# A change to a kernel

A Trainium2 kernel in Tile. Each change is traced through the code before it is run; then its result is given, and at the end why.

## The inputs

From the reference program:

~~~python
D_MODEL = 1024
BATCH = 1
SEQ = 1024
DEPTH = 1
DEC_BATCH = 8
DEC_SEQ = 1
PAST_LEN = 8192
PAGE_SIZE = 128
MIX_WIDTH = 2 * D_MODEL
CONV_CH = MIX_WIDTH // 2
CONV_GROUPS = 16
SHORT_CONV_W = 3
SSM_CH = MIX_WIDTH - CONV_CH
SSM_HEAD_DIM = 64
SSM_HEADS = SSM_CH // SSM_HEAD_DIM
SSM_GROUPS = 2
SSM_STATE = 128
SSM_CONV_W = 4
SSM_CHUNK = 128
XBC_CH = SSM_CH + 2 * SSM_GROUPS * SSM_STATE
IN_COLS = 3 * CONV_CH + SSM_CH + XBC_CH + SSM_HEADS
D_FF = 4 * D_MODEL
ALPHA = (2 * DEPTH) ** 0.25
BETA = (8 * DEPTH) ** -0.25
LN_EPS = 1e-5
RMS_EPS = 1e-5
kernel_name = 'hymba_style_shortconv_mamba2_deepnorm_adaln_step'
_first_inputs = setup_inputs
_narrow_inputs = setup_inputs
~~~

The reference program's inputs, by name, type and shape:

~~~text
x_prompt: float32 [1, 1024, 1024]
x_sample: float32 [8, 1, 1024]
state_conv: float32 [1, 8, 2, 1024]
state_ssm_conv: float32 [1, 8, 3, 1536]
state_ssm: float32 [1, 8, 16, 64, 128]
c_prompt: float32 [1, 1024]
c_sample: float32 [8, 1024]
w_ada: float32 [1, 1024, 6144]
b_ada: float32 [1, 6144]
w_in: float32 [1, 1024, 5648]
conv_w: float32 [1, 3, 1024]
conv_norm_w: float32 [1, 1024]
ssm_conv_w: float32 [1, 4, 1536]
ssm_conv_b: float32 [1, 1536]
dt_bias: float32 [1, 16]
a_log: float32 [1, 16]
d_skip: float32 [1, 16]
ssm_norm_w: float32 [1, 1024]
w_out: float32 [1, 2048, 1024]
ln1_g: float32 [1, 1024]
ln1_b: float32 [1, 1024]
w_up: float32 [1, 1024, 4096]
w_down: float32 [1, 4096, 1024]
ln2_g: float32 [1, 1024]
ln2_b: float32 [1, 1024]
~~~

## The kernel

This version passes the check below. Lines that stand in the diff are not repeated here, as marked.

~~~python
from contextlib import ExitStack
import numpy as np
import concourse.bacc as bacc
import concourse.bass as bass
import concourse.tile as tile
from concourse import mybir
from concourse.bass_utils import run_bass_kernel_spmd
F32 = mybir.dt.float32
F32R = mybir.dt.float32r
AF = mybir.ActivationFunctionType
ALU = mybir.AluOpType
PSUM = bass.MemoryType.PSUM
DRAM = bass.MemoryType.DRAM
P = 128
D = 1024
TP = 1024
NS = 8
T = TP + NS
NB = 3
BW = T // NB
KD = D // P
HEADS = 16
HD = 64
NST = 128
DFF = 4096
EPS = 1e-5
ALPHA = 2.0 ** 0.25
V_CONVW = 0
V_CNORM = V_CONVW + 24
V_SCW = V_CNORM + 8
V_SCB = V_SCW + 48
V_DSK = V_SCB + 12
V_SNORM = V_DSK + 8
V_G1 = V_SNORM + 8
V_B1 = V_G1 + 8
V_G2 = V_B1 + 8
V_B2 = V_G2 + 8
# ... lines 38 to 44 stand in the diff
def blk(ap, lo, hi):
    return ap[:, lo * BW:hi * BW].rearrange("p (b n) -> p b n", n=BW)
def build(tc, ctx, a):
    nc = tc.nc
    dma = nc.sync.dma_start
    act = nc.scalar.activation
    ts = nc.vector.tensor_scalar
    tt = nc.vector.tensor_tensor
    stt = nc.vector.scalar_tensor_tensor
    mm = nc.tensor.matmul
# ... lines 55 to 61 stand in the diff
        uid[0] += 1
        return f"{s}_{uid[0]}"
    def slab(tag, dt=F32):
        return sp.tile([P, T], dt, tag=tag, name=nm(tag), bufs=SLOTS.get(tag, 1))
    def tmp(w=T):
# ... lines 67 to 94 stand in the diff
        stt(y, w, 1.5, y, op0=ALU.add, op1=ALU.mult)
    def vc(base, j):
        return vec[:, base + j:base + j + 1]
    def wsplit(src, w=1024, tags=None):
        def part(tag, dt):
            if tags is None:
                return sp.tile([P, w], dt, tag=tag, name=nm(tag), bufs=2)
            tag = tags["raw whi wlo".split().index(tag)]
            return sp.tile([P, w], dt, tag=tag, name=nm(tag), bufs=SLOTS.get(tag, 1))
        raw = part("raw", F32)
        dma(raw, src)
        hi = part("whi", F32R)
        nc.scalar.copy(hi, raw)
        lo = part("wlo", F32R)
        tt(lo, raw, hi, op=ALU.subtract)
        return hi, lo
    order = [("win", m) for m in [40, 41, 42, 43] + list(range(32, 40))]
    for j in range(8):
        order += [("win", 8 + j), ("win", 16 + j), ("win", j)]
    order += [("win", 24 + j) for j in range(8)]
    order += [("wout", 0, m) for m in range(8)]
    resident = {}
    for b in range(NB):
        for m in range(8):
            if b and m % 2 == 0:
                continue
            order.append(("wout", 1, m) + ((("raw", f"S{m}", f"S{m + 1}"),) if m % 2 == 0 else ()))
    for f in range(NFA):
        order += [("wup", 4 * f + i) for i in range(4)] + [("wda", f, mp) for mp in range(4)]
    spare = [f"U{i}" for i in range(8, 14)] + ["C0", "C1", "C2", "C3", "G", "G"]
    for f in range(NFB):
        order += [("wup", 4 * NFA + 6 * f + i) for i in range(6)]
        for m in range(8):
            tags = ("raw", spare[2 * m - 4], spare[2 * m - 3])
            order.append(("wdb", f, m) + ((tags,) if f == NFB - 1 and m > 1 else ()))
    ahead = []
    def prefetch():
        if order:
            name, *ix = order.pop(0)
            tags = ix.pop() if isinstance(ix[-1], tuple) else None
            src = a[name]
            for i in ix:
                src = src[i]
            ahead.append(((name, *ix), wsplit(src, 768 if name == "wdb" else 1024, tags)))
    def weights(*key):
        if not ahead:
            prefetch()
        got, w = ahead.pop(0)
        assert got == key, (got, key)
        prefetch()
        return w
    def split(src, thi, tlo):
        nc.scalar.copy(thi, src)
        tt(tlo, src, thi, op=ALU.subtract)
    def cols(ap, b):
        return ap[:, b * BW:(b + 1) * BW]
    def term(ps, w, x, i, n, b):
        ko, xh, xl = x
        w_h, w_l = (t[:, ko * P:(ko + 1) * P] for t in w)
        for q, (wt, xt) in enumerate(((w_h, xh), (w_h, xl), (w_l, xh))):
            mm(ps[:, :BW], wt, cols(xt, b), start=(i == 0 and q == 0), stop=(i == n - 1 and q == 2))
    def product(w, ks, evac, blocks=range(NB)):
        for b in blocks:
            ps = psm()
# ... lines 159 to 225 stand in the diff
    sct = const("sct", (P, 8 * NS * 2))
# ... lines 227 to 240 stand in the diff
        nc.gpsimd.memset(t[:, 0:taps - 1], 0.0)
        body = t[:, taps - 1:taps - 1 + T]
        tail = t[:, taps - 1 + T:w].rearrange("p (b k) -> p b k", k=taps)
        return t, w, body, tail
    def convolve(t, w, taps, tail, state, wt, out_p, out_s):
        nc.gpsimd.tensor_copy(tail[:, :, 0:taps - 1], state)
# ... lines 247 to 253 stand in the diff
        nc.gpsimd.tensor_copy(out_s, tail[:, :, 1:taps])
        first = taps - 1 + T
        nc.gpsimd.tensor_copy(r[:, TP:T], r[:, first:first + NS * taps].rearrange("p (b k) -> p b k", k=taps)[:, :, 0]
                              if first + NS * taps <= n else
                              r[:, first:first + (NS - 1) * taps + 1:taps])
        return r
    sst4 = sst.rearrange("p (i b k) -> p i b k", i=12, k=3)
    sct4 = sct.rearrange("p (i b k) -> p i b k", i=8, k=2)
    def xbc(i, dst):
        t, w, body, tail = padded(4)
# ... lines 264 to 288 stand in the diff
    for b in range(NB):
        pd = psm()
        for k in range(KD):
            for q, x in enumerate((uh[k], ul[k])):
                mm(pd[:32, :BW], wds[:, k, :], cols(x, b), start=(k == 0 and q == 0), stop=(k == KD - 1 and q == 1))
# ... lines 294 to 381 stand in the diff
    def hview(ap):
        return ap.rearrange("p (h d) -> p h d", d=HD)
    def ssd_pre(c):
        sl = slice(c * P, (c + 1) * P)
        xg = [sp.tile([P, 2, 512], F32, tag="xg", name=nm("xg"), bufs=2) for _ in range(2)]
        pc = pss()
        for g in range(2):
            mm(pc[:, g * P:(g + 1) * P], bc[g][:, sl], bc[2 + g][:, sl], start=True, stop=True)
        cbm = sp.tile([P, 2, P], F32, tag="cbm", name=nm("cbm"))
        tt(cbm, pc[:, :2 * P].rearrange("p (g s) -> p g s", s=P), tri.unsqueeze(1).to_broadcast([P, 2, P]), op=ALU.mult)
        pb = pss()
        for g in range(2):
            nc.tensor.transpose(pb[:, g * P:(g + 1) * P], bc[g][:, sl], ident)
        bt = sp.tile([P, 2 * P], F32, tag="bt", name=nm("bt"))
        nc.scalar.copy(bt, pb[:, :2 * P])
        Gs = []
        for g in range(2):
            G = sp.tile([P, 8, P], F32, tag="G", name=nm("G"), bufs=2)
            for q in range(2):
# ... lines 401 to 410 stand in the diff
                    mm(o, lowr, dl.rearrange("p h s -> p (h s)"), start=False, stop=True)
                act(G[:, 4 * q:4 * q + 4, :].rearrange("p h s -> p (h s)"), pg, AF.Exp)
            tt(G, G, cbm[:, g].unsqueeze(1).to_broadcast([P, 8, P]), op=ALU.mult)
            px = pss()
            for i in range(4):
                nc.tensor.transpose(px[:, i * P:(i + 1) * P], xs[4 * g + i][:, sl], ident)
            tt(hview(xg[g][:, 0]), hview(px), heads(dt0, c, g), op=ALU.mult)
            tt(hview(xg[g][:, 1]), hview(px), heads(e2, c, g), op=ALU.mult)
            Gs.append(G)
        return xg, bt, Gs
    def ssd_main(c, pre):
        sl = slice(c * P, (c + 1) * P)
        xg, bt, Gs = pre
        yt = sp.tile([P, D], F32, tag="yt", name=nm("yt"))
        for g in range(2):
            gs = slice(g * 512, (g + 1) * 512)
            if c:
                po = pss()
                mm(po, bc[2 + g][:, sl], st[:, gs], start=True, stop=True)
                tt(hview(yt[:, gs]), hview(po), heads(e1, c, g), op=ALU.mult)
            py = pss()
            for h in range(8):
                mm(py[:, h * HD:(h + 1) * HD], Gs[g][:, h, :], xg[g][:, 0, h * HD:(h + 1) * HD], start=True, stop=True)
            if c:
                tt(yt[:, gs], yt[:, gs], py, op=ALU.add)
            else:
                nc.scalar.copy(yt[:, gs], py)
            pst = pss()
            mm(pst, bt[:, g * P:(g + 1) * P], xg[g][:, 1], start=True, stop=True)
            if c:
                tt(hview(st[:, gs]), hview(st[:, gs]), heads(e3, c, g), op=ALU.mult)
# ... lines 442 to 447 stand in the diff
                nc.tensor.transpose(pt[:, i * P:(i + 1) * P], yt[:, g * 512 + i * P:g * 512 + (i + 1) * P], ident)
            for i in range(4):
                x = xs[4 * g + i][:, sl]
                stt(x, x, vc(V_DSK, 4 * g + i), pt[:, i * P:(i + 1) * P], op0=ALU.mult, op1=ALU.add)
    ycd = [dp.tile([P, T], F32, tag=f"ycd{j}", name=f"ycd{j}") for j in range(8)]
    def stat(dst, w, src, n, b0=0, b1=NB):
        for b in range(b0, b1):
            c = slice(b * BW, (b + 1) * BW)
            pn = pss()
            mm(pn[:, :BW], w, src[:, c], start=True, stop=True)
            act(dst[:, c], pn[:, :BW], AF.Identity, bias=eps, scale=1.0 / n)
    def gated(j):
        gc = tmp()
# ... lines 461 to 467 stand in the diff
    def gated_norm(j, y):
        sq = tmp()
# ... lines 470 to 492 stand in the diff
        return [slab(t, F32R) for t in tags]
    kc = []
    def conv_operand(k):
        y = tmp()
        dma(y, ycd[k])
        h, l = pair(early[k] if k < 4 else (f"U{2 * k}", f"U{2 * k + 1}"))
        split(y, h, l)
        kc.append((k, h, l))
    for g in range(2):
        for j in range(4 * g, 4 * g + 4):
            sz = tmp()
            project(24 + j, lambda b, ps: act(cols(sz, b), ps, AF.Silu))
            if 2 <= j < 6:
                conv_operand(j - 2)
            tt(xs[j], xs[j], sz, op=ALU.mult)
            if j % 4 == 0:
                acc = slab("yc")
                act(acc, xs[j], AF.Square)
            else:
                act(sz, xs[j], AF.Square)
                nc.gpsimd.tensor_tensor(acc, acc, sz, op=ALU.add)
        if g:
            for k in range(4, 8):
# ... lines 516 to 526 stand in the diff
        stt(dst[:, lo:hi], ps[:, :hi - lo], mod[:, row + m, 0:1], dst[:, lo:hi], op0=ALU.mult, op1=ALU.add)
        if b == NB - 1:
            gs = sp.tile([P, NS], F32, tag="gs", name=nm("gs"))
            tt(gs, ps[:, hi - lo:], mod[:, row + m, 1:9], op=ALU.mult)
            tt(dst[:, TP:T], dst[:, TP:T], gs, op=ALU.add)
    for m in range(8):
        dma(x1[m], a["xT"][m])
        act(x1[m], x1[m], AF.Copy, scale=ALPHA)
        product(weights("wout", 0, m), kc, lambda b, ps: gate_add(x1[m], ps, M_G1, m, b))
    ks = []
    for k in range(8):
        h, l = pair(("yc", "yc") if k == 0 else early[k - 1] if k < 5 else (f"U{2 * k - 2}", f"U{2 * k - 1}"))
        split(xs[k], h, l)
        ks.append((k, h, l))
    class Norm:
        def __init__(self, x, tags):
            self.x = x
            self.base, self.s, self.q = [slab(t) for t in tags]
        def add(self, m, b0, b1):
# ... lines 546 to 573 stand in the diff
            rsqrt(self.q[:, c], w[:, c], tmp()[:, c])
        def apply(self, m, b0, b1):
            c = slice(b0 * BW, b1 * BW)
            x = self.x[m]
            tt(x[:, c], x[:, c], self.base[:, c], op=ALU.subtract)
            tt(x[:, c], x[:, c], self.q[:, c], op=ALU.mult)
    va = mod[:, M_SC2:M_SC2 + 8, :]
    vb = mod[:, M_SH2:M_SH2 + 8, :]
    vw = tmp(72).rearrange("p (k c) -> p k c", c=9)
    g1b = vec[:, V_G1:V_G1 + 8].unsqueeze(2).to_broadcast([P, 8, 9])
    b1b = vec[:, V_B1:V_B1 + 8].unsqueeze(2).to_broadcast([P, 8, 9])
    tt(vw, va, b1b, op=ALU.mult)
    tt(vb, vb, vw, op=ALU.add)
    tt(va, va, g1b, op=ALU.mult)
    agb = cp.tile([P, 16], F32, tag="agb", name="agb")
    ts(agb, vec[:, V_G1:V_G1 + 16], ALPHA, None, op0=ALU.mult)
    ln1 = Norm(x1, ("st", "U14", "U15"))
    vh = [h for _, h, _ in ks]
    vl = [l for _, _, l in ks]
    def normed(k, b):
        c = slice(b * BW, (b + 1) * BW)
        cpr = slice(b * BW, min((b + 1) * BW, TP))
        ln1.apply(k, b, b + 1)
        v = tmp()
        act(v[:, cpr], x1[k][:, cpr], AF.Identity, scale=va[:, k, 0:1], bias=vb[:, k, 0:1])
        if b == NB - 1:
# ... lines 600 to 605 stand in the diff
        for m in range(8):
            if b == 0 or m % 2:
                wo[m] = weights("wout", 1, m)
            product(wo[m], ks, lambda b, ps: gate_add(x1[m], ps, M_G1, m, b), (b,))
# ... lines 610 to 618 stand in the diff
    def hidden_start(i):
        nonlocal hn
        h, l = pair(ht[hn % len(ht)])
        hn += 1
        r = tmp()
        def evac(b, ps):
            x = cols(r, b)
            act(x, ps, AF.Relu)
            tt(x, x, x, op=ALU.mult)
            split(x, cols(h, b), cols(l, b))
        return weights("wup", i), evac, (h, l)
    def hidden(i):
        w, evac, hl = hidden_start(i)
        product(w, kv, evac)
        return hl
    for f in range(NFA):
        kh = []
        if f == 0:
            two = [hidden_start(i) for i in range(2)]
            for b in range(NB):
                for w, evac, _ in two:
                    product(w, kv, evac, (b,))
            kh = [t[2] for t in two]
        kh += [hidden(4 * f + i) for i in range(len(kh), 4)]
        for mp in range(4):
            w = weights("wda", f, mp)
            for m in (2 * mp, 2 * mp + 1):
                product(w, [(4 * (m % 2) + i, h, l) for i, (h, l) in enumerate(kh)],
                        lambda b, ps: gate_add(x1[m], ps, M_G2, m, b))
    for f in range(NFB):
        kh = [hidden(4 * NFA + 6 * f + i) for i in range(6)]
        kf = [(i, h, l) for i, (h, l) in enumerate(kh)]
        if f < NFB - 1:
            for m in range(8):
                product(weights("wdb", f, m), kf, lambda b, ps: gate_add(x1[m], ps, M_G2, m, b))
            continue
        ln2 = Norm(x1, ("xg", "xg", "yc"))
# ... lines 656 to 662 stand in the diff
            for m in range(8):
                if b == 0:
                    wd.append(weights("wdb", f, m))
                product(wd[m], kf, lambda b, ps: gate_add(x1[m], ps, M_G2, m, b), (b,))
                ln2.add(m, b, b + 1)
                if b:
                    output(m, b - 1)
            ln2.finish(b, b + 1)
        for m in range(8):
            output(m, NB - 1)
_OUT = {
    "o_y": (8, P, T),
    "o_ncp": (P, 8, 2),
    "o_ncs": (P, 8, NS, 2),
    "o_nsp": (P, 12, 3),
    "o_nss": (P, 12, NS, 3),
    "o_st": (P, D),
    "o_ssm": (8, P, NS, NST),
}
def kernel(**inputs):
    g = {k: np.asarray(v) for k, v in inputs.items()}
    c_ = np.ascontiguousarray
    f32 = np.float32
    def cols(v):
        return v.reshape(-1, P).T
    a = {}
    a["xT"] = c_(np.concatenate([g["x_prompt"][0], g["x_sample"][:, 0]], 0).T).reshape(KD, P, T)
    cc = np.concatenate([g["c_prompt"], g["c_sample"]], 0)
    a["cT"] = c_(cc.reshape(9, KD, P).transpose(2, 1, 0)).reshape(P, 72)
    wa = g["w_ada"][0]
    order = []
    for q in range(4):
        order.append(np.concatenate([wa[:, 256 * q:256 * q + 256], wa[:, D + 256 * q:D + 256 * q + 256]], 1))
    for n in range(4, 12):
        order.append(wa[:, 512 * n:512 * n + 512])
    wa = np.stack(order)
    a["wada"] = c_(wa.reshape(12, 4, 2, P, 512).transpose(0, 1, 3, 2, 4)).reshape(12, 4, P, 1024)
    wi = g["w_in"][0]
    a["win"] = c_(wi[:, :44 * P].reshape(KD, P, 44, P).transpose(2, 1, 0, 3)).reshape(44, P, 1024)
    a["wdt"] = c_(wi[:, 44 * P:].reshape(KD, P, 16).transpose(1, 0, 2)).reshape(P, 128)
    a["wout"] = c_(g["w_out"][0].reshape(2, 8, P, 8, P).transpose(0, 3, 2, 1, 4)).reshape(2, 8, P, 1024)
    a["wup"] = c_(g["w_up"][0].reshape(KD, P, 32, P).transpose(2, 1, 0, 3)).reshape(32, P, 1024)
    wd, cut = g["w_down"][0], 4 * NFA * P
    a["wda"] = c_(wd[:cut].reshape(NFA, 4, P, 4, 2, P).transpose(0, 3, 2, 4, 1, 5)).reshape(NFA, 4, P, 1024)
    a["wdb"] = c_(wd[cut:].reshape(NFB, 6, P, 8, P).transpose(0, 3, 2, 1, 4)).reshape(NFB, 8, P, 768)
    a["vec"] = c_(np.concatenate(
        [cols(g["conv_w"][0].reshape(-1)), cols(g["conv_norm_w"][0]), cols(g["ssm_conv_w"][0].reshape(-1)),
         cols(g["ssm_conv_b"][0]), cols(np.repeat(g["d_skip"][0], HD)), cols(g["ssm_norm_w"][0]),
         cols(g["ln1_g"][0]), cols(g["ln1_b"][0]), cols(g["ln2_g"][0]), cols(g["ln2_b"][0]),
         cols(g["b_ada"][0])], 1))
    row = np.concatenate([g["dt_bias"][0], g["a_log"][0]])
    both = np.stack([g["dt_bias"][0], g["a_log"][0]], 1)
    a["dtv"] = c_(np.concatenate([np.broadcast_to(row, (P, 32)), np.tile(both, (8, 1))], 1))
    a["sct"] = c_(g["state_conv"][0].reshape(NS, 2, 8, P).transpose(3, 2, 0, 1)).reshape(P, -1)
    a["sst"] = c_(g["state_ssm_conv"][0].reshape(NS, 3, 12, P).transpose(3, 2, 0, 1)).reshape(P, -1)
    a["ssm"] = c_(g["state_ssm"][0].reshape(NS, 8, P, NST).transpose(1, 2, 0, 3))
    i, j = np.arange(P)[:, None], np.arange(P)[None, :]
    a["tri"] = (i <= j).astype(f32)
    a["low"] = (i > j).astype(f32)
# ... lines 722 to 728 stand in the diff
    for n, s in _OUT.items():
        aps[n] = nc.dram_tensor(n, s, F32, kind="ExternalOutput").ap()
    with tile.TileContext(nc) as tc:
        with ExitStack() as ctx:
            build(tc, ctx, aps)
    r = run_bass_kernel_spmd(nc, [{"in_" + n: v for n, v in a.items()}], core_ids=[0]).results[0]
    y = r["o_y"].reshape(D, T).T
    return (
        c_(y[:TP]).reshape(1, TP, D),
        c_(y[TP:]).reshape(NS, 1, D),
        c_(r["o_ncp"].transpose(2, 1, 0)).reshape(1, 1, 2, D),
        c_(r["o_nsp"].transpose(2, 1, 0)).reshape(1, 1, 3, 12 * P),
        c_(r["o_st"].T).reshape(1, 1, HEADS, HD, NST),
        c_(r["o_ncs"].transpose(2, 3, 1, 0)).reshape(1, NS, 2, D),
        c_(r["o_nss"].transpose(2, 3, 1, 0)).reshape(1, NS, 3, 12 * P),
        c_(r["o_ssm"].transpose(2, 0, 1, 3)).reshape(1, NS, HEADS, HD, NST),
    )
~~~

## The check

Each version is built for the chip and then run in the instruction-level simulator with its race detector on. The run must end, and the outputs must be finite and agree with the reference within bounds. A version can fail by a data race, a semaphore race, a deadlock, NaN or inf, wrong values, a read of memory that it has not written, or a refusal by the build. The simulator fills memory that was never written with NaN and refuses most reads of bytes that still belong to an earlier tile. Tile gives a tile its slot at its first write; tiles of one tag take their slots in the order in which the code first writes them, while other ready work may be reordered; a deadlock over slots is found when the kernel is built.

## Change 1, to the kernel above

~~~diff
--- before.py
+++ after.py
@@ -38,7 +38,7 @@
 V_BADA = V_B2 + 8
 NV = V_BADA + 48
 M_SH1, M_SC1, M_G1, M_SH2, M_SC2, M_G2 = (8 * i for i in range(6))
-MMB = 5
+MMB = 4
 SLOTS = {"raw": 2, "whi": 2, "wlo": 2, "G": 2, "xg": 2, "yc": 2}
 NFB = 2
 NFA = (DFF // P - 6 * NFB) // 4
@@ -55,7 +55,7 @@
     cp = ctx.enter_context(tc.tile_pool(name="cp", bufs=1))
     sp = ctx.enter_context(tc.tile_pool(name="sp", bufs=1))
     pm = ctx.enter_context(tc.tile_pool(name="pm", bufs=MMB, space=PSUM))
-    pq = ctx.enter_context(tc.tile_pool(name="pq", bufs=8 - MMB, space=PSUM))
+    pq = ctx.enter_context(tc.tile_pool(name="pq", bufs=7 - MMB, space=PSUM))
     dp = ctx.enter_context(tc.tile_pool(name="dp", bufs=1, space=DRAM))
     uid = [0]
     def nm(s):
@@ -67,28 +67,36 @@
         return sp.tile([P, w], F32, tag="t", name=nm("t"), bufs=4)
     def psm():
         return pm.tile([P, 512], F32, tag="mm", name=nm("mm"))
+    def psa():
+        return pq.tile([P, 512], F32, tag="ada", name=nm("ada"), bufs=1)
     def pss():
         return pq.tile([P, 512], F32, tag="sm", name=nm("sm"))
     def const(name, shape):
         t = cp.tile(list(shape), F32, tag=name, name=name)
         dma(t, a[name])
         return t
-    cT = const("cT", (P, 72))
+    cT = sp.tile([P, 72], F32, tag="cbm", name="cT")
+    dma(cT, a["cT"])
     vec = const("vec", (P, NV))
-    id9 = const("id9", (18, 9))
+    ident = const("ident", (P, P))
     cs = cp.tile([P, KD, 18], F32R, tag="cs", name="cs")
     cT3 = cT.rearrange("p (k c) -> p k c", c=9)
     nc.scalar.copy(cs[:, :, 0:9], cT3)
     tt(cs[:, :, 9:18], cT3, cs[:, :, 0:9], op=ALU.subtract)
-    bada = cp.tile([P, 48], F32, tag="bada", name="bada")
-    nc.vector.tensor_copy(bada, vec[:, V_BADA:V_BADA + 48])
+    bada = vec[:, V_BADA:V_BADA + 48]
     for t0 in (M_SC1, M_G1, M_SC2, M_G2):
-        lo = t0
-        nc.vector.tensor_scalar_add(bada[:, lo:lo + 8], bada[:, lo:lo + 8], 1.0)
+        nc.vector.tensor_scalar_add(bada[:, t0:t0 + 8], bada[:, t0:t0 + 8], 1.0)
     eps = cp.tile([P, 1], F32, tag="eps", name="eps")
     nc.vector.memset(eps, EPS)
-    def rsqrt(y, v, w):
-        act(y, v, AF.Ln)
+    def after(ins, first):
+        tc.add_manual_dep(ins.ins, first.ins.name, mybir.DependencyInfo(
+            mybir.DependencyClass.NoSync, mybir.DependencyReason.DATA), reason="table")
+    def log_exp_tables():
+        return tc.keep_in_program_order(nc.scalar.preload_act_table_set("natural_log_exp_and_others"))
+    def rsqrt(y, v, w, tables=None):
+        ins = act(y, v, AF.Ln)
+        if tables is not None:
+            after(ins, tables)
         act(y, y, AF.Exp, scale=-0.5)
         act(w, y, AF.Square)
         stt(w, w, -0.5, v, op0=ALU.mult, op1=ALU.mult)
@@ -159,67 +167,68 @@
             for i, x in enumerate(ks):
                 term(ps, w, x, i, len(ks), b)
             evac(b, ps[:, :BW])
+            if not quiet[0]:
+                next(background, None)
     mod = cp.tile([P, 48, 9], F32, tag="mod", name="mod")
-    def ada_part(ps, n, kp, first, last, tags=None):
-        hi, lo = wsplit(a["wada"][n, kp], tags=tags)
-        for k2 in range(2):
-            k = 2 * kp + k2
-            mm(ps[:18, :], cs[:, k, :], hi[:, k2 * 512:(k2 + 1) * 512], start=(first and k2 == 0), stop=False)
-            mm(ps[:18, :], cs[:, k, :], lo[:, k2 * 512:(k2 + 1) * 512], start=False, stop=(last and k2 == 1))
-    def ada_out(sb, rows):
+    def ada_part(ps, k, hi, lo):
+        mm(ps[:18, :], cs[:, k, :], hi, start=(k == 0), stop=False)
+        mm(ps[:18, :], cs[:, k, :], lo, start=False, stop=(k == KD - 1))
+    def ada_out(ps, rows):
+        sb = sp.tile([18, 512], F32, tag="ahi", name=nm("ahi"))
+        nc.scalar.copy(sb, ps[:18, :])
         pt = pss()
         for q in range(4):
-            mm(pt[:, q * 9:(q + 1) * 9], sb[:, q * P:(q + 1) * P], id9, start=True, stop=True)
-        pt3 = pt[:, :36].rearrange("p (q c) -> p q c", c=9)
+            nc.tensor.transpose(pt[:, q * 18:(q + 1) * 18], sb[:, q * P:(q + 1) * P], ident[:18, :18])
+        pt3 = pt[:, :72].rearrange("p (q c) -> p q c", c=18)
         for q0, q1, r in rows:
-            tt(mod[:, r:r + q1 - q0, :], pt3[:, q0:q1, :],
-               bada[:, r:r + q1 - q0].unsqueeze(2).to_broadcast([P, q1 - q0, 9]), op=ALU.add)
+            m = mod[:, r:r + q1 - q0, :]
+            tt(m, pt3[:, q0:q1, 0:9], bada[:, r:r + q1 - q0].unsqueeze(2).to_broadcast([P, q1 - q0, 9]), op=ALU.add)
+            tt(m, m, pt3[:, q0:q1, 9:18], op=ALU.add)
     def ada_later():
         for n in range(4, 12):
-            sb = sp.tile([18, 512], F32, tag="adas", name=nm("adas"))
-            for kp in range(4):
-                ps = pss()
-                ada_part(ps, n, kp, True, True)
-                if kp:
-                    tt(sb, sb, ps[:18, :], op=ALU.add)
-                else:
-                    nc.scalar.copy(sb, ps[:18, :])
-                if kp == 3:
-                    ada_out(sb, ((0, 4, (M_G1, M_SH2, M_SC2, M_G2)[(n - 4) // 2] + 4 * (n % 2)),))
+            ps = psa()
+            for k in range(KD):
+                c = slice((k % 2) * 512, (k % 2 + 1) * 512)
+                hi, lo = wsplit(a["wada"][n, k // 2][:, c], 512, ("raw", "ahi", "alo"))
                 yield
+                ada_part(ps, k, hi, lo)
+            ada_out(ps, ((0, 4, (M_G1, M_SH2, M_SC2, M_G2)[(n - 4) // 2] + 4 * (n % 2)),))
     background = ada_later()
+    quiet = [True]
     uh = [slab(f"U{2 * j}", F32R) for j in range(KD)]
     ul = [slab(f"U{2 * j + 1}", F32R) for j in range(KD)]
     stage = [f"C{i}" for i in range(4)] + ["yc", "yc", "yt", "st"]
     late, ring = [("U12", "U13"), ("U14", "U15")], [("G", "xg")] * 2
-    parts = [("U8", "U9"), ("U10", "U11")] + late + late + ring + late + ring + ring + ring
+    parts = [("U8", "U9"), ("U10", "U11")] + late + late + ring + late + ring + [("S0", "S1"), ("S2", "S3")] + ring
     xin = []
     for q in range(4):
         for j in (2 * q, 2 * q + 1):
             x = slab(f"S{j}")
             dma(x, a["xT"][j])
             xin.append(x)
-        ps = pss()
+        ps = psa()
         for kp in range(4):
             i = 4 * q + kp
-            ada_part(ps, q, kp, kp == 0, kp == 3, (stage[i % 8], *parts[i]))
+            hi, lo = wsplit(a["wada"][q, kp], tags=(stage[i % 8], *parts[i]))
+            for k2 in range(2):
+                c = slice(k2 * 512, (k2 + 1) * 512)
+                ada_part(ps, 2 * kp + k2, hi[:, c], lo[:, c])
         if q < 2:
             prefetch()
-        sb = sp.tile([18, 512], F32, tag="adas", name=nm("adas"))
-        nc.scalar.copy(sb, ps[:18, :])
-        ada_out(sb, ((0, 2, M_SH1 + 2 * q), (2, 4, M_SC1 + 2 * q)))
+        ada_out(ps, ((0, 2, M_SH1 + 2 * q), (2, 4, M_SC1 + 2 * q)))
         for j in (2 * q, 2 * q + 1):
             x, s, b = xin[j], mod[:, M_SC1 + j], mod[:, M_SH1 + j]
+            (nc.gpsimd.tensor_scalar if j % 2 else ts)(
+                x[:, :TP], x[:, :TP], s[:, 0:1], b[:, 0:1], op0=ALU.mult, op1=ALU.add)
             nc.gpsimd.tensor_tensor(x[:, TP:], x[:, TP:], s[:, 1:9], op=ALU.mult)
             nc.gpsimd.tensor_tensor(x[:, TP:], x[:, TP:], b[:, 1:9], op=ALU.add)
-            ts(x[:, :TP], x[:, :TP], s[:, 0:1], b[:, 0:1], op0=ALU.mult, op1=ALU.add)
             split(x, uh[j], ul[j])
     wdt = sp.tile([P, KD * 16], F32, tag="cbm", name="wdt")
     dma(wdt, a["wdt"])
     tri = const("tri", (P, P))
-    low = const("low", (P, P))
+    low = tmp(P)
+    dma(low, a["low"])
     ones = const("ones", (P, P))
-    ident = const("ident", (P, P))
     half = const("half", (P, P))
     id16 = const("id16", (32, 16))
     dtv = const("dtv", (P, 34))
@@ -227,14 +236,15 @@
     sst = const("sst", (P, 12 * NS * 3))
     lowr = cp.tile([P, P], F32R, tag="lowr", name="lowr")
     nc.vector.tensor_copy(lowr, low)
+    low = lowr.bitcast(F32)
     ku = [(k, uh[k], ul[k]) for k in range(KD)]
+    todo = []
     def project(m, evac):
         product(weights("win", m), ku, evac)
-        next(background, None)
+        if todo:
+            todo.pop(0)()
     ncp = cp.tile([P, 8, 2], F32, tag="ncp", name="ncp")
-    ncs = cp.tile([P, 8, NS, 2], F32, tag="ncs", name="ncs")
     nsp = cp.tile([P, 12, 3], F32, tag="nsp", name="nsp")
-    nss = cp.tile([P, 12, NS, 3], F32, tag="nss", name="nss")
     def padded(taps):
         w = taps - 1 + T + NS * taps
         t = tmp(w)
@@ -247,7 +257,7 @@
         nc.gpsimd.tensor_copy(tail[:, :, taps - 1], t[:, taps - 1 + TP:taps - 1 + T])
         n = w - taps + 1
         r = tmp(n)
-        ts(r, t[:, 0:n], wt(0), None, op0=ALU.mult)
+        act(r, t[:, 0:n], AF.Copy, scale=wt(0))
         for k in range(1, taps):
             stt(r, t[:, k:k + n], wt(k), r, op0=ALU.mult, op1=ALU.add)
         nc.gpsimd.tensor_copy(out_p, t[:, TP:TP + taps - 1])
@@ -264,25 +274,25 @@
         project(32 + i, lambda b, ps: nc.scalar.copy(cols(body, b), ps))
         xbc_conv(i, dst, t, w, tail)
     def xbc_conv(i, dst, t, w, tail):
-        r = convolve(t, w, 4, tail, sst4[:, i], lambda k: vc(V_SCW + 12 * k, i), nsp[:, i], nss[:, i])
+        r = convolve(t, w, 4, tail, sst4[:, i], lambda k: vc(V_SCW + 12 * k, i), nsp[:, i], sst4[:, i])
         act(dst, r[:, :T], AF.Silu, bias=vc(V_SCB, i))
     bc = [slab(f"C{i}") for i in range(4)]
     xs = [slab(f"S{j}") for j in range(8)]
     pair0 = [(padded(4), weights("win", 40 + i)) for i in range(2)]
-    banks = [(i, b, psm()) for i, b in ((0, 0), (0, 1), (0, 2), (1, 0), (1, 1))]
+    banks = [(i, b, psm() if i + b < 3 else pss()) for i, b in ((0, 0), (0, 1), (0, 2), (1, 0), (1, 1), (1, 2))]
     for k in range(KD):
         for i, b, ps in banks:
             term(ps, pair0[i][1], ku[k], k, KD, b)
     for i, b, ps in banks:
         nc.scalar.copy(cols(pair0[i][0][2], b), ps[:, :BW])
-    product(pair0[1][1], ku, lambda b, ps: nc.scalar.copy(cols(pair0[1][0][2], b), ps), range(2, 3))
+    quiet[0] = False
     for i in range(2):
         t, w, body, tail = pair0[i][0]
         xbc_conv(8 + i, bc[i], t, w, tail)
     for i in range(2, 4):
         xbc(8 + i, bc[i])
     wdt3 = wdt.rearrange("p (k h) -> p k h", h=16)
-    wds = sp.tile([P, KD, 32], F32R, tag="dh", name="wds")
+    wds = sp.tile([P, KD, 32], F32R, tag="dh", name="wds", bufs=2)
     nc.scalar.copy(wds[:, :, 0:16], wdt3)
     tt(wds[:, :, 16:32], wdt3, wds[:, :, 0:16], op=ALU.subtract)
     dts = tmp()
@@ -294,88 +304,99 @@
         nc.scalar.copy(cols(dts[:32], b), pd[:32, :BW])
     NC = TP // P
     DW = NC * HEADS + NS
-    pt = pss()
-    for c in range(NC):
-        mm(pt[:, c * 16:(c + 1) * 16], dts[:32, c * P:(c + 1) * P], id16, start=True, stop=True)
-    mm(pt[:16, 128:136], id16, dts[:32, TP:T], start=True, stop=True)
+    def dt_rows(dst, src, bias):
+        tt(dst, src[0], bias, op=ALU.add)
+        tt(dst, dst, src[1], op=ALU.add)
     def small(tag, w=DW, dt=F32, p=P):
         return cp.tile([p, w], dt, tag=tag, name=tag)
-    dt0, dt1, dt2, dt3 = small("dt0"), tmp(DW), tmp(DW), tmp(DW)
+    dt0 = small("dt0")
     nc.vector.memset(dt0, 0.0)
-    tt(dt0[:, :128].rearrange("p (c h) -> p c h", h=16), pt[:, :128].rearrange("p (c h) -> p c h", h=16),
-       dtv[:, 0:16].unsqueeze(1).to_broadcast([P, NC, 16]), op=ALU.add)
-    tt(dt0[:16, 128:136], pt[:16, 128:136], dtv[:16, 32:33].to_broadcast([16, NS]), op=ALU.add)
-    stt(dt1, dt0, -1.0, dt0, op0=ALU.mult, op1=ALU.max)
-    act(dt1, dt1, AF.Exp, scale=-1.0)
-    ea = cp.tile([P, 34], F32, tag="ea", name="ea")
-    act(ea, dtv, AF.Exp)
-    ts(dt2, dt1, 2.0, None, op0=ALU.add)
-    nc.vector.reciprocal(dt2, dt2)
-    tt(dt1, dt1, dt2, op=ALU.mult)
-    tt(dt2, dt1, dt1, op=ALU.mult)
-    nterm = 9
-    ts(dt3, dt2, 1.0 / (2 * nterm + 1), 1.0 / (2 * nterm - 1), op0=ALU.mult, op1=ALU.add)
-    for n in range(nterm - 2, -1, -1):
-        tt(dt3, dt3, dt2, op=ALU.mult)
-        ts(dt3, dt3, 1.0 / (2 * n + 1), None, op0=ALU.add)
-    tt(dt3, dt3, dt1, op=ALU.mult)
-    ts(dt0, dt0, 0.0, None, op0=ALU.max)
-    stt(dt0, dt3, 2.0, dt0, op0=ALU.mult, op1=ALU.add)
     dta = small("dta")
-    stt(dta[:, :128].rearrange("p (c h) -> p c h", h=16), dt0[:, :128].rearrange("p (c h) -> p c h", h=16), -1.0,
-        ea[:, 16:32].unsqueeze(1).to_broadcast([P, NC, 16]), op0=ALU.mult, op1=ALU.mult)
     dds = cp.tile([16, 2 * NS], F32, tag="dds", name="dds")
-    nc.vector.tensor_copy(dds[:, 0:NS], dt0[:16, 128:136])
-    stt(dds[:, NS:], dt0[:16, 128:136], -1.0, ea[:16, 33:34].to_broadcast([16, NS]), op0=ALU.mult, op1=ALU.mult)
-    act(dds[:, NS:], dds[:, NS:], AF.Exp)
     dah = small("dah", 128, F32R)
     dal = small("dal", 128, F32R)
-    split(dta[:, :128], dah, dal)
     e1, e2, e3 = small("e1", 128), small("e2", 128), small("e3", 128)
-    for dst, w in ((e1, tri), (e2, low), (e3, ones)):
-        pe = pss()
-        mm(pe[:, :128], w, dta[:, :128], start=True, stop=True)
-        act(dst, pe[:, :128], AF.Exp)
-    tt(e2, e2, dt0[:, :128], op=ALU.mult)
-    pt = pss()
-    for i in range(4):
-        nc.tensor.transpose(pt[:NS, i * P:(i + 1) * P], bc[i][:, TP:T], ident)
-    bcs = tmp(512)[:NS]
-    nc.scalar.copy(bcs, pt[:NS, :])
+    ddx = cp.tile([P, 8, 16], F32, tag="ddx", name="ddx")
     bcd = dp.tile([NS, 512], F32, tag="bcd", name="bcd")
-    dma(bcd, bcs)
-    pdd = pss()
-    sel = tmp()
-    nc.vector.tensor_copy(sel[:16, :D].rearrange("p (h d) -> p h d", d=HD),
-                          id16[:16, :].unsqueeze(2).to_broadcast([16, HEADS, HD]))
-    for j in range(8):
-        mm(pdd[:, j * 16:(j + 1) * 16], sel[:16, j * P:(j + 1) * P], dds, start=True, stop=True)
-    ddx = cp.tile([P, 8, 16], F32, tag="ddx", name="ddx")
-    nc.scalar.copy(ddx, pdd[:, :128].rearrange("p (j c) -> p j c", c=16))
-    def sample_step(g):
-        bb = sp.tile([P, NS, P], F32, tag="G", name=nm("G"), bufs=2)
-        cb = sp.tile([P, NS, P], F32, tag="G", name=nm("G"), bufs=2)
-        dma(bb, bcd[:, g * P:(g + 1) * P].partition_broadcast(P))
-        dma(cb, bcd[:, (2 + g) * P:(3 + g) * P].partition_broadcast(P))
-        for j in range(4 * g, 4 * g + 4):
-            s0 = sp.tile([P, NS, NST], F32, tag="xg", name=nm("xg"), bufs=2)
-            w0 = sp.tile([P, NS, NST], F32, tag="xg", name=nm("xg"), bufs=2)
-            dma(s0, a["ssm"][j])
-            xdt = sp.tile([P, NS], F32, tag="xdt", name=nm("xdt"))
-            x = xs[j][:, TP:T]
-            tt(xdt, x, ddx[:, j, 0:NS], op=ALU.mult)
-            tt(s0, s0, ddx[:, j, NS:].unsqueeze(2).to_broadcast([P, NS, NST]), op=ALU.mult)
-            nc.gpsimd.tensor_tensor(w0, bb, xdt.unsqueeze(2).to_broadcast([P, NS, NST]), op=ALU.mult)
-            tt(s0, s0, w0, op=ALU.add)
-            dma(a["o_ssm"][j], s0)
-            nc.gpsimd.tensor_tensor(w0, s0, cb, op=ALU.mult)
-            ys = sp.tile([P, NS], F32, tag="ys", name=nm("ys"))
-            nc.vector.tensor_reduce(ys, w0, axis=mybir.AxisListType.X, op=ALU.add)
-            stt(x, x, vc(V_DSK, j), ys, op0=ALU.mult, op1=ALU.add)
+    def dt_start():
+        pt = pss()
+        for c in range(NC):
+            nc.tensor.transpose(pt[:, c * 32:(c + 1) * 32], dts[:32, c * P:(c + 1) * P], ident[:32, :32])
+        p4 = pt[:, :256].rearrange("p (c q h) -> p c q h", q=2, h=16)
+        dt_rows(dt0[:, :128].rearrange("p (c h) -> p c h", h=16), (p4[:, :, 0], p4[:, :, 1]),
+                dtv[:, 0:16].unsqueeze(1).to_broadcast([P, NC, 16]))
+        mm(pt[:16, 256:264], id16, dts[:32, TP:T], start=True, stop=True)
+        tt(dt0[:16, 128:136], pt[:16, 256:264], dtv[:16, 32:33].to_broadcast([16, NS]), op=ALU.add)
+        softplus()
+        act(dtv, dtv, AF.Exp)
+        stt(dta[:, :128].rearrange("p (c h) -> p c h", h=16), dt0[:, :128].rearrange("p (c h) -> p c h", h=16), -1.0,
+            dtv[:, 16:32].unsqueeze(1).to_broadcast([P, NC, 16]), op0=ALU.mult, op1=ALU.mult)
+        nc.vector.tensor_copy(dds[:, 0:NS], dt0[:16, 128:136])
+        stt(dds[:, NS:], dt0[:16, 128:136], -1.0, dtv[:16, 33:34].to_broadcast([16, NS]), op0=ALU.mult, op1=ALU.mult)
+        act(dds[:, NS:], dds[:, NS:], AF.Exp)
+        split(dta[:, :128], dah, dal)
+    def dt_sums():
+        for dst, w in ((e1, tri), (e2, low), (e3, ones)):
+            pe = pss()
+            mm(pe[:, :128], w, dta[:, :128], start=True, stop=True)
+            act(dst, pe[:, :128], AF.Exp)
+        tt(e2, e2, dt0[:, :128], op=ALU.mult)
+    def sample_rows():
+        pt = pss()
+        for i in range(4):
+            nc.tensor.transpose(pt[:NS, i * P:(i + 1) * P], bc[i][:, TP:T], ident)
+        bcs = tmp(512)[:NS]
+        nc.scalar.copy(bcs, pt[:NS, :])
+        dma(bcd, bcs)
+        pdd = pss()
+        sel = tmp()
+        nc.vector.tensor_copy(sel[:16, :D].rearrange("p (h d) -> p h d", d=HD),
+                              id16[:16, :].unsqueeze(2).to_broadcast([16, HEADS, HD]))
+        for j in range(8):
+            mm(pdd[:, j * 16:(j + 1) * 16], sel[:16, j * P:(j + 1) * P], dds, start=True, stop=True)
+        nc.scalar.copy(ddx, pdd[:, :128].rearrange("p (j c) -> p j c", c=16))
+    def softplus():
+        dt1, dt2, dt3 = tmp(DW), tmp(DW), tmp(DW)
+        stt(dt1, dt0, -1.0, dt0, op0=ALU.mult, op1=ALU.max)
+        act(dt1, dt1, AF.Exp, scale=-1.0)
+        ts(dt2, dt1, 2.0, None, op0=ALU.add)
+        nc.vector.reciprocal(dt2, dt2)
+        tt(dt1, dt1, dt2, op=ALU.mult)
+        tt(dt2, dt1, dt1, op=ALU.mult)
+        nterm = 9
+        ts(dt3, dt2, 1.0 / (2 * nterm + 1), 1.0 / (2 * nterm - 1), op0=ALU.mult, op1=ALU.add)
+        for n in range(nterm - 2, -1, -1):
+            tt(dt3, dt3, dt2, op=ALU.mult)
+            ts(dt3, dt3, 1.0 / (2 * n + 1), None, op0=ALU.add)
+        tt(dt3, dt3, dt1, op=ALU.mult)
+        ts(dt0, dt0, 0.0, None, op0=ALU.max)
+        stt(dt0, dt3, 2.0, dt0, op0=ALU.mult, op1=ALU.add)
+    wide = {}
+    def sample_step(j):
+        g = j // 4
+        if j % 4 == 0:
+            for i, nme in ((g, "b"), (2 + g, "c")):
+                wide[nme] = sp.tile([P, NS, P], F32, tag="G", name=nm("G"), bufs=2)
+                dma(wide[nme], bcd[:, i * P:(i + 1) * P].partition_broadcast(P))
+        s0, w0 = (sp.tile([P, NS, NST], F32, tag="xg", name=nm("xg"), bufs=2) for _ in range(2))
+        dma(s0, a["ssm"][j])
+        xdt = sp.tile([P, NS], F32, tag="xdt", name=nm("xdt"))
+        x = xs[j][:, TP:T]
+        ptt = nc.gpsimd.tensor_tensor
+        ptt(s0, s0, ddx[:, j, NS:].unsqueeze(2).to_broadcast([P, NS, NST]), op=ALU.mult)
+        ptt(xdt, x, ddx[:, j, 0:NS], op=ALU.mult)
+        ptt(w0, wide["b"], xdt.unsqueeze(2).to_broadcast([P, NS, NST]), op=ALU.mult)
+        tt(s0, s0, w0, op=ALU.add)
+        dma(a["o_ssm"][j], s0)
+        ptt(w0, s0, wide["c"], op=ALU.mult)
+        ys = sp.tile([P, NS], F32, tag="ys", name=nm("ys"))
+        nc.vector.tensor_reduce(ys, w0, axis=mybir.AxisListType.X, op=ALU.add)
+        stt(x, x, vc(V_DSK, j), ys, op0=ALU.mult, op1=ALU.add)
+    dt_start()
+    todo += [lambda: None, dt_sums, sample_rows]
+    todo += [lambda: None] + [lambda j=j: sample_step(j) for j in range(8)]
     for i in range(8):
         xbc(i, xs[i])
-        if i == 3:
-            sample_step(0)
     st = sp.tile([P, D], F32, tag="st", name="st")
     def heads(ap, c, g):
         return ap[:, c * 16 + 8 * g:c * 16 + 8 * g + 8].unsqueeze(2).to_broadcast([P, 8, HD])
@@ -401,10 +422,10 @@
                 pg = pss()
                 for r in range(2):
                     h0 = c * 16 + 8 * g + 4 * q + 2 * r
-                    dh = sp.tile([P, 2, P], F32R, tag="dh", name=nm("dh"))
-                    dl = sp.tile([P, 2, P], F32R, tag="dl", name=nm("dl"))
+                    dh = sp.tile([P, 2, P], F32R, tag="dh", name=nm("dh"), bufs=2)
+                    dl = sp.tile([P, 2, P], F32R, tag="dl", name=nm("dl"), bufs=2)
                     for d, src in ((dh, dah), (dl, dal)):
-                        tt(d, tri.unsqueeze(1).to_broadcast([P, 2, P]),
+                        nc.gpsimd.tensor_tensor(d, tri.unsqueeze(1).to_broadcast([P, 2, P]),
                            src[:, h0:h0 + 2].unsqueeze(2).to_broadcast([P, 2, P]), op=ALU.mult)
                     o = pg[:, r * 256:(r + 1) * 256]
                     mm(o, lowr, dh.rearrange("p h s -> p (h s)"), start=True, stop=False)
@@ -442,6 +463,9 @@
                 tt(st[:, gs], st[:, gs], pst, op=ALU.add)
             else:
                 nc.scalar.copy(st[:, gs], pst)
+        return yt
+    def ssd_end(c, yt):
+        sl = slice(c * P, (c + 1) * P)
         for g in range(2):
             pt = pss()
             for i in range(4):
@@ -461,7 +485,7 @@
         project(8 + j, lambda b, ps: nc.scalar.copy(cols(gc, b), ps))
         t, w, body, tail = padded(3)
         project(16 + j, lambda b, ps: tt(cols(body, b), ps, cols(gc, b), op=ALU.mult))
-        r = convolve(t, w, 3, tail, sct4[:, j], lambda k: vc(V_CONVW + 8 * k, j), ncp[:, j], ncs[:, j])
+        r = convolve(t, w, 3, tail, sct4[:, j], lambda k: vc(V_CONVW + 8 * k, j), ncp[:, j], sct4[:, j])
         y = slab("yc")
         project(j, lambda b, ps: tt(cols(y, b), ps, cols(r, b), op=ALU.mult))
         return y
@@ -470,23 +494,25 @@
         act(sq, y, AF.Square)
         stat(sq, half, sq, HD)
         rs = tmp()
-        rsqrt(rs, sq, tmp())
+        rsqrt(rs, sq, tmp(), tables)
         stt(y, y, vc(V_CNORM, j), rs, op0=ALU.mult, op1=ALU.mult)
         dma(ycd[j], y)
+    tables = log_exp_tables()
     y = gated(0)
-    sample_step(1)
     pre = ssd_pre(0)
     for c in range(NC):
-        ssd_main(c, pre)
+        yt = ssd_main(c, pre)
         if c + 1 < NC:
             pre = ssd_pre(c + 1)
+        ssd_end(c, yt)
+        if c + 1 < NC:
             y1 = gated(c + 1)
         gated_norm(c, y)
         y = y1
     dma(a["o_nsp"], nsp)
-    dma(a["o_nss"], nss)
+    dma(a["o_nss"], sst4)
     dma(a["o_ncp"], ncp)
-    dma(a["o_ncs"], ncs)
+    dma(a["o_ncs"], sct4)
     dma(a["o_st"], st)
     early = [("C0", "C1"), ("C2", "C3"), ("G", "G"), ("xg", "xg")]
     def pair(tags):
@@ -516,11 +542,12 @@
                 conv_operand(k)
         stat(acc, ones, acc, 512)
         rs = tmp()
-        rsqrt(rs, acc, tmp())
+        rsqrt(rs, acc, tmp(), log_exp_tables())
         for j in range(4 * g, 4 * g + 4):
             stt(xs[j], xs[j], vc(V_SNORM, j), rs, op0=ALU.mult, op1=ALU.mult)
     for _ in background:
         pass
+    quiet[0] = True
     x1 = [slab(f"U{m}") for m in range(8)]
     def gate_add(dst, ps, row, m, b):
         lo, hi = b * BW, min((b + 1) * BW, TP)
@@ -546,28 +573,32 @@
             c = slice(b0 * BW, b1 * BW)
             x = self.x[m]
             if m == 0:
-                self.total(self.base, x, P, b0, b1)
+                self.total(self.base, (x,), P, b0, b1)
             tt(x[:, c], x[:, c], self.base[:, c], op=ALU.subtract)
             if m == 0:
                 act(self.q[:, c], x[:, c], AF.Square)
-            else:
-                w = tmp()
-                act(w[:, c], x[:, c], AF.Square)
-                nc.gpsimd.tensor_tensor(self.q[:, c], self.q[:, c], w[:, c], op=ALU.add)
-                if m == 1:
-                    tt(self.s[:, c], self.x[0][:, c], x[:, c], op=ALU.add)
-                else:
-                    tt(self.s[:, c], self.s[:, c], x[:, c], op=ALU.add)
-        def total(self, dst, src, n, b0, b1):
+                return
+            w = tmp()
+            act(w[:, c], x[:, c], AF.Square)
+            if m == 7:
+                self.last = w
+                return
+            nc.gpsimd.tensor_tensor(self.q[:, c], self.q[:, c], w[:, c], op=ALU.add)
+            tt(self.s[:, c], (self.s if m > 1 else self.x[0])[:, c], x[:, c], op=ALU.add)
+        def total(self, dst, srcs, n, b0, b1, bias=None):
             for b in range(b0, b1):
                 c = slice(b * BW, (b + 1) * BW)
                 pn = pss()
-                mm(pn[:, :BW], ones, src[:, c], start=True, stop=True)
-                act(dst[:, c], pn[:, :BW], AF.Copy, scale=1.0 / n)
+                for i, src in enumerate(srcs):
+                    mm(pn[:, :BW], ones, src[:, c], start=(i == 0), stop=(i == len(srcs) - 1))
+                if bias is None:
+                    act(dst[:, c], pn[:, :BW], AF.Copy, scale=1.0 / n)
+                else:
+                    act(dst[:, c], pn[:, :BW], AF.Identity, scale=1.0 / n, bias=bias)
         def finish(self, b0, b1):
             c = slice(b0 * BW, b1 * BW)
-            self.total(self.base, self.s, D, b0, b1)
-            stat(self.q, ones, self.q, D, b0, b1)
+            self.total(self.base, (self.s, self.x[7]), D, b0, b1)
+            self.total(self.q, (self.q, self.last), D, b0, b1, eps)
             w = self.s
             act(w[:, c], self.base[:, c], AF.Square)
             tt(w[:, c], self.q[:, c], w[:, c], op=ALU.subtract)
@@ -600,6 +631,8 @@
             tt(v[:, TP:], x1[k][:, TP:], va[:, k, 1:9], op=ALU.mult)
             tt(v[:, TP:], v[:, TP:], vb[:, k, 1:9], op=ALU.add)
         split(v[:, c], vh[k][:, c], vl[k][:, c])
+    def rescale(k, b):
+        c = slice(b * BW, (b + 1) * BW)
         act(x1[k][:, c], x1[k][:, c], AF.Identity, scale=agb[:, k:k + 1], bias=agb[:, 8 + k:9 + k])
     wo = {}
     for b in range(NB):
@@ -610,9 +643,12 @@
             ln1.add(m, b, b + 1)
             if b:
                 normed(m, b - 1)
+                rescale(m, b - 1)
         ln1.finish(b, b + 1)
     for k in range(8):
         normed(k, NB - 1)
+    for k in range(8):
+        rescale(k, NB - 1)
     kv = [(k, vh[k], vl[k]) for k in range(8)]
     ht = [("S0", "S1"), ("S2", "S3"), ("S4", "S5"), ("S6", "S7"), ("U14", "U15"), ("yt", "st")]
     hn = 0
@@ -656,7 +692,10 @@
         def output(m, b):
             c = slice(b * BW, (b + 1) * BW)
             ln2.apply(m, b, b + 1)
-            act(x1[m][:, c], x1[m][:, c], AF.Identity, scale=vc(V_G2, m), bias=vc(V_B2, m))
+            if b == NB - 1 and m % 2:
+                ts(x1[m][:, c], x1[m][:, c], vc(V_G2, m), vc(V_B2, m), op0=ALU.mult, op1=ALU.add)
+            else:
+                act(x1[m][:, c], x1[m][:, c], AF.Identity, scale=vc(V_G2, m), bias=vc(V_B2, m))
             dma(a["o_y"][m, :, c], x1[m][:, c])
         wd = []
         for b in range(NB):
@@ -722,7 +761,6 @@
     a["ones"] = np.ones((P, P), f32)
     a["ident"] = np.eye(P, dtype=f32)
     a["half"] = (i // HD == j // HD).astype(f32)
-    a["id9"] = np.tile(np.eye(9, dtype=f32), (2, 1))
     a["id16"] = np.tile(np.eye(16, dtype=f32), (2, 1))
     nc = bacc.Bacc("TRN2", target_bir_lowering=False, num_devices=1)
     aps = {n: nc.dram_tensor("in_" + n, v.shape, F32, kind="ExternalInput").ap() for n, v in a.items()}
~~~

### Trace

1. Hunks in order.
   - MMB becomes 4; pq becomes 3 slots plus one "ada" bank.
   - cT moves to tag "cbm"; id9 goes and ident comes earlier; bada becomes a slice of vec; table preload helpers are added.
   - `product` advances `background` once per block; the ada path uses half-width pieces in tags "ahi"/"alo".
   - `parts` gains S0 to S3; odd x tiles are scaled on GpSimd.
   - low becomes a temporary, then a bitcast of lowr; a `todo` list is popped in `project`.
   - sst and sct are updated in place; the first convolution tap moves to ScalarE.
   - Six banks replace five plus a separate product; "dh"/"dl" get two slots.
   - The dt code is split into functions; `sample_step` is per j (tags "G", "xg") and queued in `todo`.
   - The dh/dl products move to GpSimd; ssd_main is split; Norm, rescale and output are altered.

2. PSUM banks: 4 "mm" + 3 "sm" + 1 "ada" = 8 banks of 2 KiB, which is the whole 16 KiB that the Trainium skill's PSUM page gives per partition.

3. `psm() if i + b < 3 else pss()` gives sums 0, 1, 2, 1, 2, 3, so five "mm" tiles on four slots. Does the fifth, (1,1), block for ever? Its first matmul needs the release of one of the four holders, most likely (0,0), whose release needs the k = 7 terms of (0,0) and the copy to `pair0[0]`. Those terms need only ku and the first weights, not (1,1). They are ready work that may go ahead of the blocked matmul. There is no cycle here, only a loss of order.

4. Phase-one ada. `parts` has 2+2+2+2+2+2+2+2 = 16 entries. i = 12 and 13 use S0 to S3, whose xin tiles are last read by `split` at q = 0 and 1. xs is first written to those tags later. `ada_part(ps, 2 * kp + k2, ...)` runs k = 0 to 7, starting at k = 0 and stopping at k = 7. The transposes give 18 columns, and the two adds sum columns 0:9 and 9:18, each with one PSUM input.

5. Background ada. hi/lo are written before `yield` and read after it. "ahi" goes hi0, part0, hi1, up to part7, then sb, each freed by work that the code places before the next write. The "ada" bank is freed by the copy to sb. `for _ in background` drains the rest.

6. In-place states: `tail[:, :, 0:taps-1]` copies the state before `out_s` is written from tail, and tail is another tile. dtv is exponentiated after both bias adds. Softplus takes three temporaries after the last read of dts. Those close.

7. Space changes little but the total is near the limit, so it is added up.
   - sp: 36 slabs × 4128 = 148608; t, 4 × 4288 = 17152; raw/whi/wlo, 24576; ahi/alo, 4096; dh/dl, 4096; cbm and bt, 2048; xdt, ys, gs, 96. Sum 200672.
   - cp, rounded to 32 bytes: vec 768, ident 512, cs 576, eps 32, mod 1728, tri/ones/half 1536, id16 64, dtv 160, sct 512, sst 1152, lowr 512, ncp 64, nsp 160, dt0/dta 1088, dds 64, dah/dal 1024, e1 to e3 1536, ddx 512, agb 64. Sum 12064.
   - Together 212736 against about 212,800: about 100 bytes remain by this sum.

8. Is every `sample_step` emitted before the SSD phase takes "G" and "xg"? The list is `[lambda: None, dt_sums, sample_rows]` and then `[lambda: None]` plus eight steps, 12 entries. `project` pops one entry per call.
   - xbc(0) to xbc(3) pop the empty entry, dt_sums, sample_rows and the second empty entry.
   - xbc(4) to xbc(7) pop steps 0 to 3. Step 3 reads xs[3], written by then.
   - `gated(0)` calls `project` three times (8+j, 16+j, j), so it pops steps 4, 5 and 6.
   - That is 11 pops. Step 7 remains.

9. Next in the code are `pre = ssd_pre(0)`, `ssd_main(0, pre)`, `ssd_pre(1)` and `ssd_end`, none of which calls `project`. Step 7 is emitted only inside the first `project` of `gated(1)`.

10. Tag "G", `bufs=2`. Step 4 writes `wide["b"]` and `wide["c"]` for g = 1, filling both slots. Step 7 has j % 4 = 3, so it reads those same two tiles: `ptt(w0, wide["b"], ...)` and `ptt(w0, s0, wide["c"], ...)`. Neither is released before step 7. ssd_pre(0) first writes its G tiles through `act(G[:, 4 * q:...], pg, AF.Exp)` and so waits for one of them.

11. Could step 7 be reordered ahead, as in step 3? It needs two "xg" slots for s0 and w0. In code order, "xg" is first written by step 6's pair, ssd_pre(0)'s two tiles, ssd_pre(1)'s two tiles, and only then step 7's s0 and w0. With two slots, step 7's pair needs the chunk 0 and chunk 1 tiles released first.

12. The chunk 0 xg tiles are released after their readers in ssd_main(0), among them `mm(py[...], Gs[g][:, h, :], xg[g][:, 0, ...])`, which reads chunk 0's G. The cycle is: chunk 0's G waits for a wide tile, the wide tile for step 7, step 7 for xg slots, those for chunk 0's xg, and that for the py matmul, which reads chunk 0's G. Each link is a slot or a data dependency, so reordering opens none of them.

13. Remaining places, briefly. `act(r, t[:, 0:n], AF.Copy, scale=wt(0))` has a per-partition pointer scale, which the skill's ScalarE page allows for ACTIVATE. dh/dl on GpSimd read and write SBUF only. In Norm, `self.last` is set at m = 7 before `finish`, and s then holds rows 0 to 6 with x[7] added by the second matmul. In `rescale`, x1 is rescaled after `normed` reads it. What `keep_in_program_order` and `bitcast` accept is not on the printed lines.

14. Weighing. The five-on-four "mm" allocation resolves by reordering, and space fits by the sum. The left-over sample step closes a cycle over "G" and "xg" on every schedule, which the build's scheduling should meet before any simulation. The forecast is a deadlock over slots found when the kernel is built; a builder refusal over space or an unseen call is the lesser possibility.

Verdict before the run: it deadlocks (chance of passing: 4 in 100).

### Result

The version deadlocked.

~~~text
DeadlockException: Deadlock detected!
Tile U0_1093_6620 (needed by I-6628, InstDMACopy from kernel.py::560) is waiting for a slot of tag 'U0' of pool 'sp' (bufs=1); all of that tag's slots are held by U0_1_85.
Tile U1_1094_6621 (needed by I-6717, InstDMACopy from kernel.py::560) is waiting for a slot of tag 'U1' of pool 'sp' (bufs=1); all of that tag's slots are held by U1_9_93.
Tile U2_1095_6622 (needed by I-6806, InstDMACopy from kernel.py::560) is waiting for a slot of tag 'U2' of pool 'sp' (bufs=1); all of that tag's slots are held by U2_2_86.
Tile U3_1096_6623 (needed by I-6895, InstDMACopy from kernel.py::560) is waiting for a slot of tag 'U3' of pool 'sp' (bufs=1); all of that tag's slots are held by U3_10_94.
Tile U4_1097_6624 (needed by I-6984, InstDMACopy from kernel.py::560) is waiting for a slot of tag 'U4' of pool 'sp' (bufs=1); all of that tag's slots are held by U4_3_87.
Tile U5_1098_6625 (needed by I-7073, InstDMACopy from kernel.py::560) is waiting for a slot of tag 'U5' of pool 'sp' (bufs=1); all of that tag's slots are held by U5_11_95.
Tile U6_1099_6626 (needed by I-7162, InstDMACopy from kernel.py::560) is waiting for a slot of tag 'U6' of pool 'sp' (bufs=1); all of that tag's slots are held by U6_4_88.
Tile U7_1100_6627 (needed by I-7251, InstDMACopy from kernel.py::560) is waiting for a slot of tag 'U7' of pool 'sp' (bufs=1); all of that tag's slots are held by U7_12_96.
Tile G_405_2460 (needed by I-2474, InstActivation from kernel.py::433) is waiting for a slot of tag 'G' of pool 'sp' (bufs=2); all of that tag's slots are held by G_352_2177, G_353_2179.
Tile sm_423_2512 (needed by I-2517, InstMatmult from kernel.py::431) is waiting for a slot of tag 'sm' of pool 'pq' (bufs=3); all of that tag's slots are held by sm_406_2461, sm_411_2475, sm_418_2498.
Tile dh_442_2575 (needed by I-2577, InstTensorTensor from kernel.py::428) is waiting for a slot of tag 'dh' of pool 'sp' (bufs=2); all of that tag's slots are held by dh_424_2513, dh_426_2519.
[cut]
~~~

## Trying a fix

Steps 8 to 12 found this: `G_405_2460` is chunk 0's first G in `ssd_pre(0)`, and `G_352_2177` and `G_353_2179` are step 4's `wide` pair, kept for step 7. The "sm", "dh" and "U" waits shown follow from it; the message is cut. A repair must emit step 7 before `ssd_pre(0)`.

~~~diff
--- before.py
+++ after.py
@@ -500,4 +500,6 @@
     tables = log_exp_tables()
     y = gated(0)
+    while todo:
+        todo.pop(0)()
     pre = ssd_pre(0)
     for c in range(NC):
~~~

Eleven entries are popped by the end of `gated(0)`, and the loop emits the twelfth, step 7. Its "xg" pair then directly follows step 6's, and both `wide` tiles lose their last reader before any SSD tile is first written. The step takes no "t" or PSUM tile, and xs[7] is already written. The "mm" banks were evidently passed. What remains is a second fault hidden in the later phases, or in values, which the build never reached. Chance of passing: 82 in 100.

The patched version passed the check.

The run confirms that emitting step 7 before `ssd_pre(0)` removes the cycle, and that nothing behind it fails the check. It does not time the result, and the patched version was not run on a chip. The patch cures the fault: the loop drains only the one entry left over. That a repair must emit step 7 before `ssd_pre(0)` was too strict: a step 7 that read `wide` tiles under tags of its own, for example, would not hold the "G" slots, though the about 100 bytes left have no room for such tiles. It gives up placing that step between the projections of `gated(1)`. Removing one empty entry from `todo` would be another place to mend; no run here tried it.

## Why change 1 failed

A queued step that reads tiles which an earlier step wrote, as step 7 reads the `wide` pair of step 4, keeps their slots held until it has been emitted and has read them. `project` pops one `todo` entry per call, while `ssd_pre` and `ssd_main` make no such call. Before the change, `sample_step(1)` was called directly ahead of `ssd_pre(0)` and emitted its four steps whole, so no sample tile had a reader left when the SSD phase began.

On a chip. The build stops while the instructions are being ordered, so no program exists and nothing reaches a chip.

The trace in hindsight. Steps 8 to 12 decided it and hold. Recounted and holding: eight banks in step 2, 16 `parts` entries in step 4, and 200672 + 12064 = 212736 bytes, about 100 under the limit, in step 7.

The first result already settled step 3: the wide tiles hold their slots, and their data passes through `bcd` from `bc[1]`, which needs the fifth "mm" tile's copy. So that tile did not block for good. The patched version keeps the change's tiles and calls, so its pass settles that the space fits and that the builder accepts `keep_in_program_order` and `bitcast` as used, which step 13 left open.

To carry over. When work is queued and popped one entry per call, count entries against the calls made before the next phase that writes the same tags. An entry left over that still reads an earlier tile can close a slot cycle with that phase.
